# Choosing which Strassen–Winograd products of the FFN use a full-width bank, and how their PSUM accumulation is opened

A Trainium2 kernel in Tile, reviewed for correctness before it was run.

## The reference

~~~python
import math
import jax, jax.numpy as jnp
from jax import lax
import numpy as np
D_MODEL = 1024
BATCH = 1
SEQ = 512
DEPTH = 1
MIX_WIDTH = D_MODEL
FNET_WIDTH = MIX_WIDTH // 2
FNET_GROUPS = 4
FNET_GROUP_DIM = FNET_WIDTH // FNET_GROUPS
HEAD_DIM = 64
N_Q_HEADS = (MIX_WIDTH - FNET_WIDTH) // HEAD_DIM
N_KV_HEADS = 2
GQA_GROUP = N_Q_HEADS // N_KV_HEADS
ATTN_WIDTH = N_Q_HEADS * HEAD_DIM
KV_WIDTH = N_KV_HEADS * HEAD_DIM
IN_WIDTH = FNET_WIDTH + ATTN_WIDTH + 2 * KV_WIDTH
D_FF = 2752
GRID_W = 64
AXIS_DIM = HEAD_DIM // 2
ROPE_THETA = 10000.0
Q_BLOCK = 128
EPS = 1e-6
kernel_name = "hybrid_fnet_gqa_axial_macaron_encoder"
def rms_norm(x, g):
    xf = x.astype(jnp.float32)
    y = xf * lax.rsqrt(jnp.mean(xf * xf, axis=-1, keepdims=True) + EPS)
    return (y * g.astype(jnp.float32)).astype(x.dtype)
def swiglu(h, w_gate, w_up, w_down):
    return (jax.nn.silu(h @ w_gate) * (h @ w_up)) @ w_down
def axial_rope_tables(seq):
    rows = seq // GRID_W
    row_idx = jnp.repeat(jnp.arange(rows, dtype=jnp.float32), GRID_W)
    col_idx = jnp.tile(jnp.arange(GRID_W, dtype=jnp.float32), rows)
    inv_freq = ROPE_THETA ** (-jnp.arange(0, AXIS_DIM, 2, dtype=jnp.float32) / AXIS_DIM)
    ang_r = row_idx[:, None] * inv_freq[None, :]
    ang_c = col_idx[:, None] * inv_freq[None, :]
    return jnp.cos(ang_r), jnp.sin(ang_r), jnp.cos(ang_c), jnp.sin(ang_c)
def rotate(x, cos, sin):
    half = x.shape[-1] // 2
    x1, x2 = x[..., :half], x[..., half:]
    c = cos[None, :, None, :].astype(x.dtype)
    s = sin[None, :, None, :].astype(x.dtype)
    return jnp.concatenate([x1 * c - x2 * s, x1 * s + x2 * c], axis=-1)
def apply_axial_rope(x, tables):
    cr, sr, cc, sc = tables
    return jnp.concatenate([rotate(x[..., :AXIS_DIM], cr, sr),
                            rotate(x[..., AXIS_DIM:], cc, sc)], axis=-1)
def fourier_mixer(hf, fnet_w, fnet_b):
    b, s, _ = hf.shape
    g = hf.reshape(b, s, FNET_GROUPS, FNET_GROUP_DIM).astype(jnp.float32)
    mixed = jnp.real(jnp.fft.fft2(g, axes=(1, 3), norm="ortho")).astype(hf.dtype)
    out = jnp.einsum('bsgc,gcd->bsgd', mixed, fnet_w) + fnet_b[None, None]
    return out.reshape(b, s, FNET_WIDTH)
def gqa_attention(q, k, v, q_norm, k_norm):
    b, s, _ = q.shape
    q = rms_norm(q.reshape(b, s, N_Q_HEADS, HEAD_DIM), q_norm)
    k = rms_norm(k.reshape(b, s, N_KV_HEADS, HEAD_DIM), k_norm)
    v = v.reshape(b, s, N_KV_HEADS, HEAD_DIM)
    tables = axial_rope_tables(s)
    q = apply_axial_rope(q, tables)
    k = apply_axial_rope(k, tables)
    scale = 1.0 / math.sqrt(HEAD_DIM)
    n_blocks = s // Q_BLOCK
    qb = q.reshape(b, n_blocks, Q_BLOCK, N_KV_HEADS, GQA_GROUP, HEAD_DIM)
    qb = jnp.moveaxis(qb, 1, 0)
    def attend_block(q_blk):
        scores = jnp.einsum('bqhgd,bkhd->bhgqk', q_blk, k).astype(jnp.float32) * scale
        p = jax.nn.softmax(scores, axis=-1).astype(v.dtype)
        return jnp.einsum('bhgqk,bkhd->bqhgd', p, v)
    o = lax.map(attend_block, qb)
    o = jnp.moveaxis(o, 0, 1)
    return o.reshape(b, s, ATTN_WIDTH)
def setup_inputs(seed: int = 0) -> dict:
    key = jax.random.key(seed)
    ks = jax.random.split(key, 20)
    D, F = D_MODEL, D_FF
    nrm = lambda k, shape, fan_in: jax.random.normal(k, shape, jnp.float32) * fan_in ** -0.5
    gain = lambda k, n: 1.0 + 0.05 * jax.random.normal(k, (n,), jnp.float32)
    return {
        "x": jax.random.normal(ks[0], (BATCH, SEQ, D), jnp.float32),
        "ffn1_norm": gain(ks[1], D),
        "ffn1_w_gate": nrm(ks[2], (D, F), D),
        "ffn1_w_up": nrm(ks[3], (D, F), D),
        "ffn1_w_down": nrm(ks[4], (F, D), F),
        "mix_norm": gain(ks[5], D),
        "w_in": nrm(ks[6], (D, IN_WIDTH), D),
        "fnet_w": nrm(ks[7], (FNET_GROUPS, FNET_GROUP_DIM, FNET_GROUP_DIM), FNET_GROUP_DIM),
        "fnet_b": 0.02 * jax.random.normal(ks[8], (FNET_GROUPS, FNET_GROUP_DIM), jnp.float32),
        "q_norm": gain(ks[9], HEAD_DIM),
        "k_norm": gain(ks[10], HEAD_DIM),
        "w_out": nrm(ks[11], (MIX_WIDTH, D), MIX_WIDTH),
        "ffn2_norm": gain(ks[12], D),
        "ffn2_w_gate": nrm(ks[13], (D, F), D),
        "ffn2_w_up": nrm(ks[14], (D, F), D),
        "ffn2_w_down": nrm(ks[15], (F, D), F),
        "final_norm": gain(ks[16], D),
    }
def reference(x, ffn1_norm, ffn1_w_gate, ffn1_w_up, ffn1_w_down, mix_norm, w_in,
              fnet_w, fnet_b, q_norm, k_norm, w_out, ffn2_norm, ffn2_w_gate,
              ffn2_w_up, ffn2_w_down, final_norm):
    for _ in range(DEPTH):
        x = x + 0.5 * swiglu(rms_norm(x, ffn1_norm), ffn1_w_gate, ffn1_w_up, ffn1_w_down)
        h = rms_norm(x, mix_norm)
        u = h @ w_in
        o0 = FNET_WIDTH
        o1 = o0 + ATTN_WIDTH
        o2 = o1 + KV_WIDTH
        f_out = fourier_mixer(u[..., :o0], fnet_w, fnet_b)
        a_out = gqa_attention(u[..., o0:o1], u[..., o1:o2], u[..., o2:], q_norm, k_norm)
        x = x + jnp.concatenate([f_out, a_out], axis=-1) @ w_out
        x = x + 0.5 * swiglu(rms_norm(x, ffn2_norm), ffn2_w_gate, ffn2_w_up, ffn2_w_down)
    return rms_norm(x, final_norm)
_drawn_inputs = setup_inputs
def setup_inputs(seed=0):
    import zlib
    import numpy as np
    out = dict(_drawn_inputs(seed))
    spreads = {}
    factors = {'fnet_b': 4.642, 'q_norm': 8.0, 'k_norm': 8.0, 'ffn2_norm': 3.19}
    for name, (base, spread) in spreads.items():
        noise = np.random.default_rng([zlib.crc32(name.encode()), seed]).standard_normal(out[name].shape)
        drawn = base * np.exp(spread * noise) if base else spread * noise
        out[name] = __import__('jax').numpy.asarray(drawn.astype(out[name].dtype))
    for name, factor in factors.items():
        out[name] = (out[name] * factor).astype(out[name].dtype)
    return out
~~~

## The kernel before

This version passed the check below.

Parts that the change does not touch are left out, as marked.

~~~python
import concourse.bass as bass
import concourse.tile as tile
from concourse import mybir
from concourse._compat import with_exitstack
from concourse.masks import make_identity
F32 = mybir.dt.float32
F32R = mybir.dt.float32r
BF16 = mybir.dt.bfloat16
AF = mybir.ActivationFunctionType
ALU = mybir.AluOpType
AX = mybir.AxisListType
P = 128
S = 512
D = 1024
KD = D // P
F = 2752
NF = F // P
FT = F - NF * P
NC = 2 * NF + 1
HD = 64
EPS = 1e-6
WARM = 9
FURTHER = 36
FURTHER_IN = "f0", "f1", "f2", "f3"
ROOM = 64
FRONT, LOWER, NEAR = 16, -12, 4
ASIDE = 40
NS = 12
GROUPS1 = ((0, "t", 1, 2), range(3, 9), range(9, 15), range(15, 21))
GROUPS2 = ((0, "t", 1), range(2, 8), range(8, 14), range(14, 21))
PLACES = 7
HALF = S // 2
WIDE = ('a11', 's2', 's3', 'a22')
USES = "a11", "a12", "s1", "s2", "s4", "s3", "a22"
PIECES = (0, 2, 2, 0, 2, 1, 1)
KH = KD // 2
SKIP = 4
LAST = 3
CUT = 1, P // 2
HI_DVE = ("f0", "f1")
SWAP_DMA = ("q1", "q2", "q3")
ORDERED = {getattr(mybir.EngineType, e) for e in ("PE", "DVE", "Activation", "Pool", "SP")}
ORDER = """
wk.r wq2.r wq0.r wq1.r wk.h wk.l wv.r k.0 k.1 wq0.h k.2 wq0.l k.3 wq1.h k.4 k.5 k.6 k.7 n1.c k.sq q0.0 cos
wq2.h q0.1 k.pq q0.2 q0.3 n1.m k.rc f0.r q0.4 q0.5 k.s0 q0.6 wq2.l k.s1 q0.7 k.sw q0.sq q2.0 wq1.l kw kp wv.h
q0.pq q1.0 k.rs q0.rc q2.1 q1.1 q1.2 q0.s0 q1.3 km q1.4 q0.sw k0.0 wv.l k1.0 q1.5 q1.6 q0.rs q0.ah q0.bh k0.3
q1.7 k0.2 k1.1 q1.sq k1.3 k0.1 q2.2 wq3.r q2.3 q1.sw q0.al q0.s1 k1.2 v.0 q0.bl q2.4 s001 s002 q1.rc s011
wq3.h m001 s010 m011 pos q2.5 s013 v.1 q1.sd q2.6 m010 e011 q2.7 e001 m002 m013 wq3.l s012 e002 s000 e010
e013 v.2 m012 f1.r q2.sq q2.sw v.3 q1.rs f0.h q3.0 v.4 e012 s003 g01 g02 v.5 f3.r m003 q1.ah q1.pq q3.1 v.6
q2.sd m000 q3.2 n002 v.7 q1.bh n001 q1.s0 n012 q1.al e000 e003 q1.s1 q1.bl f1.h s103 n1.p q3.3 g00 q3.4 g03
q2.rc vt n000 q3.5 n003 vp m103 t000 f1.l vs t003 n011 f0.l n010 q3.6 e103 n013 q3.7 t001 h000 h001 t002
q2.rs q3.sw s101 l001 v.h f00.0 l000 f2.r h002 m101 s110 q2.bh s111 l002 v.l f02.0 m111 q2.bl q3.sq f2.h o0.r
f00.1 s100 e101 f00.u m110 m100 e111 t011 g11 q3.sd s112 v000 v001 m112 h003 q2.pq h011 f02.1 l003 l011 v002
s113 s102 q2.ah q2.s0 n101 q2.s1 e100 e110 v003 t010 n111 f02.e h010 m113 t012 q2.al m102 h012 e113 e102
q3.rc o00.c t013 g13 f03.0 e112 l010 f02.h g10 f2.l f03.1 f01.0 fw.r o1.r n103 n100 v010 s213 l012 q3.pq g12
h013 o00.a q3.rs n102 f01.1 m213 f3.h f01.u q3.s0 v011 s203 v012 l013 t100 e213 fw.h m203 n110 t101 h100 h101
t102 f3.l t103 v013 l100 f10.0 o01.c q3.ah f10.1 f03.e s210 l101 h102 o01.a f03.h e203 s202 n112 l102 g23
q3.bh s212 v100 m210 n113 n203 v101 m212 h103 e210 fw.l q3.s1 m202 f12.0 t113 f02.l f12.1 r0.h l103 f10.u
q3.al s201 t110 v102 s200 v103 o4.r e212 h113 r0.l f12.e f03.l t111 t112 n213 e202 m200 f11.0 h110 o10.c l110
o10.a f13.0 m201 o2.r h111 e200 f12.h e201 g20 s211 q3.bl o0.h g22 o3.r l111 n200 m211 s303 f11.1 e211 m303
f13.1 n202 map1 f11.u v110 o1.h o5.r l113 map0 o0.l h112 f13.e f12.l d00 s313 map0.h v111 g21 l112 e303
map0.l n201 m313 map1.h s301 d01 f13.h d0.h t200 n210 d10 m301 f13.l d11 h200 n212 d1.h v112 t201 d0.l v113
map1.l c0.s l200 h201 o6.r d1.l t203 o11.c l201 t202 c0.c c0.q c1.s o11.a h203 e313 e301 h202 s312 v200 l203
# ... lines 64 to 78 left out
def encoder(ctx, tc, A, out):
    nc = tc.nc
    cp = ctx.enter_context(tc.tile_pool(name="const", bufs=1))
    wp = ctx.enter_context(tc.tile_pool(name="weights", bufs=3))
    whole = cp.tile([P, FRONT + NS * KD * P + 2 * ROOM], F32R, name="ring")
    ring = whole[:, FRONT:]
    taken = []
    def room(pool, n):
        pool.tile([P, n // 4], F32, name=f"room{len(rooms)}")
# ... lines 88 to 90 left out
    tp = ctx.enter_context(tc.tile_pool(name="temps", bufs=2))
    pp = ctx.enter_context(tc.tile_pool(name="psum", bufs=8, space=bass.MemoryType.PSUM))
    def bank(name):
        return pp.tile([P, S], F32, tag="bank", name=name)
    gx = cp.tile([P, 4 * KD + KD * S], F32, name="gx")
# ... lines 96 to 123 left out
    def raw_tile(src, name, n=KD):
        raw = wp.tile([P, KD, P], F32, tag="raw", name=f"raw_{name}")
# ... lines 126 to 130 left out
    def parts_of(n):
        return (slice(0, CUT[1]), slice(CUT[1], HALF)) if n == CUT[0] else (slice(0, HALF),)
    def weights(src, name, n=KD, raw=None, by_dma=False, skip=0):
        raw = raw or raw_tile(src, name, n)
        hi, lo = weight_slots(n, skip)
        if name in HI_DVE:
            nc.vector.tensor_copy(hi[:, :n, :], raw[:, :n, :])
        else:
            nc.scalar.copy(hi[:, :n, :], raw[:, :n, :])
        if by_dma:
            rest_by_dma(lo, hi, src)
        else:
            lows(lo[:, :n, :], raw[:, :n, :], hi[:, :n, :])
        return hi, lo
    def turned(ap):
        return ap.rearrange("p (a b c) -> p b a c", b=4, c=4)
    def product(ps, whi, wlo, mhi, mlo, first, last, cut=False, turn=False):
        if turn:
            ps, mhi, mlo = turned(ps), turned(mhi), turned(mlo)
            for a, b in ((whi, mhi), (whi, mlo), (wlo, mhi)):
                nc.tensor.matmul(ps, a, b, start=first and b is mhi and a is whi, stop=last and a is wlo)
            return
        nc.tensor.matmul(ps, whi, mhi, start=first, stop=False)
        for t in parts_of(CUT[0]) if cut else (slice(0, ps.shape[-1]),):
            nc.tensor.matmul(ps[:, t], whi, mlo[:, t], start=False, stop=False)
        nc.tensor.matmul(ps, wlo, mhi, start=False, stop=last)
    class Norm:
        def __init__(self, n):
            self.n = n
            self.acc = tp.tile([P, S], F32, tag="acc", name=f"acc{n}")
            self.r = cp.tile([P, 4], F32, name=f"r{n}")
            self.ms = cp.tile([P, 4], F32, name=f"ms{n}")
            self.rb = cp.tile([P, S], F32, tag="rb", bufs=2, name=f"rb{n}")
# ... lines 164 to 166 left out
        def scale_high(self, k, by=None):
            g = gains[:, self.n, k : k + 1]
            if by:
                by.tensor_scalar(out=hh[k], in0=x[k], scalar1=g, scalar2=None, op0=ALU.mult)
            else:
                nc.scalar.activation(hh[k], x[k], AF.Copy, scale=g)
        def scale_low(self, k):
# ... lines 174 to 177 left out
        def square(self, k, t=slice(0, S)):
            sq = self.acc if k == 0 else tp.tile([P, S], F32, tag="sq", name=f"sq{self.n}_{k}_{t.start}")
# ... lines 180 to 188 left out
        def column(self, parts, c0=0, c1=4):
# ... lines 190 to 193 left out
            self.power(c0, c1)
        def sum(self, ps, c, parts, first=True, last=True, **how):
            for i, p in enumerate(parts):
                nc.tensor.matmul(
                    ps[:, 2 * c : 2 * c + 2], p[:, c * P : (c + 1) * P], ones,
                    start=first and i == 0, stop=last and i == len(parts) - 1, **how,
                )
        def mean(self, ps, c0, c1):
# ... lines 202 to 227 left out
    def ffn(norm, after, wgu, wd, wdt, groups, opening, closing):
        n_ = norm.n
        n_plain = len(groups[0])
        with tc.tile_pool(name=f"act{n_}", bufs=1) as ap, tc.tile_pool(name=f"sums{n_}", bufs=2) as sp:
            room(ap, 128)
            acts = ap.tile([P, PLACES * 2 * S + ROOM], F32R, name=f"at{n_}")
            at = acts[:, FRONT + LOWER : FRONT + LOWER + PLACES * 2 * S].rearrange("p (n a b) -> p n a b", a=2, b=S)
            rt = ap.tile([P, 7, KH, 2, HALF], F32R, name=f"rt{n_}")
# ... lines 236 to 244 left out
            ]
            def gate(c, between={}, by_dma=False):
                whi, wlo = weights(wgu[c], f"gu{n_}_{c}", by_dma=by_dma)
                ps = bank(f"gu{n_}_{c}")
                for k in range(KD):
                    between.get(k, int)()
                    product(ps, whi[:, k, :], wlo[:, k, :], hh[k], hl[k], k == 0, k == KD - 1, turn=True)
                return ps
            def tail_weights():
                raw = wp.tile([P, D], F32, tag="raw", name=f"rawt{n_}")
# ... lines 255 to 259 left out
                for i in range(2):
                    c = slice(i * S, (i + 1) * S)
                    wt.append(tp.tile([P, S], F32R, tag="sq", name=f"wt{n_}_{i}"))
# ... lines 263 to 265 left out
            def operands(rp, i0, i1):
                for i in range(i0, i1):
                    b = sp.tile([P, 4, HALF], F32, tag="raw_g", name=f"b{n_}_{i}")
# ... lines 269 to 274 left out
                    t = sp.tile([P, 4, HALF], F32, tag=("s12", "s34")[i % 2], bufs=1, name=f"t{n_}_{i}")
                    for o, (p, q) in enumerate(((b12, b11), (b22, t[:, 0]), (b22, b12), (b21, t[:, 1]))):
                        nc.vector.tensor_tensor(out=t[:, o], in0=p, in1=q, op=ALU.subtract)
                    for src, c in ((b[:, 1:], slice(0, 3)), (t, slice(3, 7))):
                        h, l = rt[:, c, i, 0], rt[:, c, i, 1]
                        nc.scalar.copy(h, src)
                        if src is t or i < (1 if n_ else 2):
                            lows(l, src, h)
                        else:
                            rest_by_dma(l, h, src)
            def back(ts):
                plain[:] = [t for t in plain if all(t is not q for q in ts)]
            def take():
                taken.append((own or shared).pop(0))
                return taken[-1]
            def give(*ts):
                for t in ts:
                    taken[:] = [q for q in taken if q is not t]
                    (shared if any(t is q for q in slots[KD:]) else own).append(t)
            def prepare(j):
                g = sp.tile([P, KD * P], F32, tag="raw_g", name=f"raw_g{n_}_{j}")
                u = wp.tile([P, KD * P], F32, tag="raw", name=f"raw_u{n_}_{j}")
                for t, c in ((g, 2 * j), (u, 2 * j + 1)):
                    nc.sync.dma_start(out=t.rearrange("p (a b) -> p a b", b=P), in_=wgu[c])
                a11, a12, a21, a22 = g[:, :S], g[:, S:], u[:, :S], u[:, S:]
                s12 = sp.tile([P, 2 * S], F32, tag="s12", bufs=1, name=f"s12_{n_}_{j}")
                s34 = sp.tile([P, 2 * S], F32, tag="s34", bufs=1, name=f"s34_{n_}_{j}")
                w = {}
                def both(names, src):
                    hi, lo = (take() for _ in range(2))
                    nc.scalar.copy(hi, src)
                    lows(lo, src, hi)
                    for i, n in enumerate(names):
                        w[n] = tuple(t[:, i * S : (i + 1) * S] for t in (hi, lo))
                    w[max(names, key=USES.index), "slots"] = hi, lo
                def single(n, src):
                    t = take()
                    hi, lo = t[:, :S], t[:, S:]
                    nc.scalar.copy(hi, src)
                    lows(lo, src, hi)
                    w[n] = hi, lo
                    w[n, "slots"] = (t,)
                def combine(out, a, b, op):
                    nc.vector.tensor_tensor(out=out, in0=a, in1=b, op=op)
                return w, [
                    (both, ("a11", "a12"), g),
                    (combine, s12[:, :S], a21, a22, ALU.add),
                    (combine, s12[:, S:], s12[:, :S], a11, ALU.subtract),
                    (both, ("s1", "s2"), s12),
                    (single, "a22", a22),
                    (combine, s34[:, :S], a11, a21, ALU.subtract),
                    (combine, s34[:, S:], a12, s12[:, S:], ALU.subtract),
                    (both, ("s3", "s4"), s34),
                ]
            def seven(js, done):
                done = [done]
                banks = {}
                def multiply(ps, wn, on, w, first):
                    whi, wlo = w[wn]
                    for i in range(KH):
                        ks, m = slice(i * P, (i + 1) * P), part[on][:, i].rearrange("p a b -> p (a b)")
                        start, stop = first and i == 0, i == KH - 1
                        if wn in WIDE:
                            nc.tensor.matmul(turned(ps), whi[:, ks], turned(m), start=start, stop=False, skip_group_check=True)
                        else:
                            for o in range(2):
                                t = slice(o * HALF, (o + 1) * HALF)
                                nc.tensor.matmul(
                                    ps[:, :HALF], whi[:, ks], m[:, t], start=start and o == 0, stop=False,
                                    skip_group_check=True,
                                )
                        nc.tensor.matmul(
                            ps[:, :HALF], wlo[:, ks], m[:, :HALF], start=False, stop=stop, skip_group_check=True
                        )
                    give(*w.get((wn, "slots"), ()))
                def added(out, ps, other, n):
                    nc.vector.tensor_tensor(out=out, in0=ps[:, :HALF], in1=other, op=ALU.add)
                    if n in WIDE:
                        nc.vector.tensor_tensor(out=out, in0=ps[:, HALF:], in1=out, op=ALU.add)
                def kept(out, ps, wide):
                    nc.scalar.copy(out, ps[:, HALF:] if wide else ps[:, :HALF])
                    if wide:
                        nc.vector.tensor_tensor(out=out, in0=ps[:, :HALF], in1=out, op=ALU.add)
                def part_tile(n, j):
                    return sp.tile([P, HALF], F32, tag=n, name=f"{n}{n_}_{j}")
                def step(j, w, n):
                    b = banks.setdefault(j, {})
                    if n == 0:
                        b["r"], b["p1"] = bank(f"r{n_}_{j}"), part_tile("p1", j)
                        multiply(b["r"], "a11", "b11", w, True)
                        kept(b["p1"], b["r"], "a11" in WIDE)
                    elif n == 1:
                        ps = bank(f"p2{n_}_{j}")
                        multiply(ps, "a12", "b21", w, True)
                        b["g"] = tp.tile([P, S], F32, tag="g", name=f"g{n_}_{j}")
                        added(b["g"][:, HALF:], ps, b["p1"], "a12")
                    elif n == 3:
                        b["q"], b["p5"] = bank(f"q{n_}_{j}"), part_tile("p5", j)
                        multiply(b["q"], "s1", "t1", w, True)
                        kept(b["p5"], b["q"], "s1" in WIDE)
                    elif n == 4:
                        multiply(b["r"], "s2", "t2", w, False)
                        b["u2"] = part_tile("u2", j)
                        kept(b["u2"], b["r"], "a11" in WIDE)
                    elif n == 5:
                        multiply(b["q"], "s4", "b22", w, False)
                        added(b["g"][:, :HALF], b["q"], b["u2"], "s4")
                        nc.scalar.activation(b["g"], b["g"], AF.Silu)
                    elif n == 6:
                        multiply(b["r"], "s3", "t3", w, False)
                        b["u"] = tp.tile([P, S], F32, tag="u", name=f"u{n_}_{j}")
                        u = b["u"][:, :HALF]
                        if "a11" in WIDE:
                            added(u, b["r"], b["p5"], "a11")
                        else:
                            nc.scalar.copy(u, b["r"][:, :HALF])
                            nc.vector.tensor_tensor(out=u, in0=u, in1=b["p5"], op=ALU.add)
                    elif n == 9:
                        multiply(b["r"], "a22", "t4", w, False)
                        u, i = b["u"], place(j)
                        h, l = at[:, i, 0], at[:, i, 1]
                        kept(u[:, HALF:], b["r"], "a11" in WIDE)
                        nc.vector.tensor_tensor(out=u, in0=b["g"], in1=u, op=ALU.mult)
                        nc.scalar.copy(h, u)
                        lows(l, u, h)
                        del banks[j]
                for s in range(7 * len(js)):
                    i, n = divmod(s, 7)
                    if n == 2 and i:
                        step(js[i - 1], done[i - 1][0], 9)
                    if n == 0 and i + 1 < len(js):
                        done.append(prepare(js[i + 1]))
                        ahead = list(done[-1][1])
                    if n != 2:
                        step(js[i], done[i][0], n)
                    if i + 1 < len(js):
                        for _ in range(PIECES[n]):
                            f, *a = ahead.pop(0)
                            f(*a)
                return lambda: step(js[-1], done[-1][0], 9)
            def down(d, group, gi):
                js = [j for j in group if j != "t"]
                src, halves_ = wd[d][:, js[0] : js[-1] + 1, :], closing and gi == len(groups) - 1 and d >= KD - LAST
                raw = raws[d] = raw_tile(src, f"dn{n_}_{d}_{gi}", len(js))
                whi, wlo = weights(src, "", len(js), raw, skip=SKIP if halves_ else 0)
                if halves_:
                    token_weights(d, js)
                w = wt[d // 4][:, d % 4 * P : (d % 4 + 1) * P]
                def steps(ps, t):
                    for i, j in enumerate(group):
                        h, l = (at[:, where[j], o, t] for o in range(2))
                        first, last = i == 0, i == len(group) - 1
                        turn = t == every
                        if j == "t":
                            o, h, l = (turned(p) if turn else p for p in (ps[:, t], h, l))
                            nc.tensor.matmul(o, w, h, start=first, stop=False)
                            nc.tensor.matmul(o, w, l, start=False, stop=last)
                        else:
                            k = j - js[0]
                            cut = first and d == KD - LAST and t == slice(0, HALF)
                            product(ps[:, t], whi[:, k, :], wlo[:, k, :], h, l, first, last, cut, turn)
                        yield
                return steps
# ... lines 438 to 445 left out
            def by_tokens(ps, c, group):
                t = slice(c * P, (c + 1) * P)
                for i in range(LAST):
                    nc.tensor.matmul(
                        ps[:, i * P : (i + 1) * P], x[KD - LAST + i][:, t], ident, is_transpose=True,
                        start=i == 0, stop=False, skip_group_check=True,
                    )
                for j in group:
                    h, l = (at[:, where[j], o, t] for o in range(2))
                    whi, wlo = (w[:, j - group[0]] for w in tw)
                    for a, b in ((h, whi), (l, whi), (h, wlo)):
                        nc.tensor.matmul(
                            turned(ps[:, : LAST * P]), a, turned(b), start=False, stop=j == group[-1] and b is wlo,
                            skip_group_check=True,
                        )
                    yield
            def finished(c):
                return sp.tile([P, D], F32, tag="raw_g", name=f"y{c}")
# ... lines 464 to 468 left out
            for gi, group in enumerate(groups):
                last = gi == len(groups) - 1
                ahead = []
                if gi:
                    rest = seven(range(group[0] + 1, min(group[-1] + 2, NF)), ready)
                else:
                    lent = [acts[:, FRONT + i * KD * P : FRONT + (i + 1) * KD * P] for i in range(PLACES - 4, PLACES)]
                    plain.extend(lent)
# ... lines 477 to 482 left out
                    for i, c in enumerate(left):
                        pss.setdefault(c // 2, []).append(gate(c, by_dma=i in (1,) if n_ else i > 0))
                        if due:
                            j = due.pop(0)
                            evacuate(at[:, place(j)], n_, pss[j], norm)
                        if c % 2 and c != left[-1]:
                            due.append(c // 2)
                        while len(parts) * len(left) > (len(left) - 1 - i) * KH:
                            o = parts.pop(0)
                            operands(row[0], o, o + 1)
                    def rest():
                        evacuate(at[:, place(n_plain - 1)], n_, pss[n_plain - 1], norm)
                def added(d, ps):
                    residual(d, ps, every)
                    if last:
                        (after.sums if closing else after.add)(d)
                    if ahead:
                        f, *a = ahead.pop(0)
                        f(*a)
                waiting, downs = [], []
                for d in range(KD):
                    if last and closing and d == KD - LAST:
                        closing(
                            [(e, down(e, group, gi)) for e in range(d, KD)], residual,
                            lambda ps, c: by_tokens(ps, c, group), finished,
                        )
                        break
                    if last and d == KD - 2:
                        back(lent)
                    ps = bank(f"dn{n_}_{d}_{gi}")
                    while len(downs) < min(d + 1 + (0 if gi or not n_ else 2), KD):
                        downs.append(down(len(downs), group, gi))
                    steps = downs[d](ps, every)
                    for _ in range(len(group) - (last and d < 2)):
                        next(steps)
                    waiting.append((d, ps, steps))
                    if d == (1 if gi else 2) and not last:
                        ready = prepare(groups[gi + 1][0] + 1)
                        ahead.extend(ready[1])
# ... lines 522 to 527 left out
                    for d_, ps, steps in waiting:
                        for _ in steps:
                            pass
                        added(d_, ps)
                    waiting = []
                for f, *a in ahead:
# ... lines 534 to 537 left out
    def evacuate(at, n_, pss, norm):
        g = tp.tile([P, S], F32, tag="g", name=f"g{n_}p")
        u = tp.tile([P, S], F32, tag="u", name=f"u{n_}p")
        h, l = at[:, 0], at[:, 1]
        if len(pss) == 2:
# ... lines 543 to 547 left out
            lows(l, u, h)
        else:
            o, p = slice(FT, P), slice(0, FT)
            nc.vector.tensor_tensor(out=u, in0=pss[0], in1=norm.rb, op=ALU.mult)
# ... lines 552 to 557 left out
    raws = [wp.tile([P, 2, 4, P], F32, tag="raw", name=f"raw_first{i}") for i in range(KH)]
# ... lines 559 to 562 left out
    for _ in range(WARM):
        nc.tensor.matmul(busy, *one, start=True, stop=True)
    ones = cp.tile([P, 2], F32, name="ones")
    nc.vector.memset(ones, 1.0)
    nc.scalar.activation(cp.tile([P, 2], F32, name="table"), ones, AF.Silu)
# ... lines 568 to 578 left out
    ident = cp.tile([P, P], F32, name="ident")
    make_identity(nc, ident)
    halves = cp.tile([P, 2], F32, name="halves")
# ... lines 582 to 584 left out
    mhalf = cp.tile([P, 8], F32, name="mhalf")
    nc.vector.memset(mhalf, -0.5)
    qkg = cp.tile([P, 2], F32, name="qkg")
    fb = cp.tile([P, 4], F32, name="fb")
    def opening1(gate, column, row):
        pss = [bank(f"gu0_{c}") for c in range(4)]
        ws = []
        def highs(i, k):
            n0.scale_high(k, None if k else nc.vector)
            hi, _ = ws[i]
            for c in (slice(0, 2), slice(2, 4)) if k == 0 else (slice(0, 4),):
                nc.scalar.copy(hi[:, k % 2, c], raws[i][:, k % 2, c])
        def weight_lows(i, k):
            hi, lo = ws[i]
            lows(lo[:, k % 2], raws[i][:, k % 2], hi[:, k % 2])
        def products(k):
            hi, lo = ws[k // 2]
            passes = [(c, w, m) for w, m in ((hi, hh), (hi, hl), (lo, hh)) for c in range(4)]
            for n, (c, w, m) in enumerate(passes):
# ... lines 604 to 607 left out
                nc.tensor.matmul(
                    turned(pss[c]), w[:, k % 2, c], turned(m[k]), start=k == 0 and m is hh and w is hi,
                    stop=k == KD - 1 and w is lo,
                )
        ss = []
# ... lines 613 to 640 left out
    with tc.tile_pool(name="mix", bufs=1) as mp, tc.tile_pool(name="mixt", bufs=1) as mt:
        room(mp, 96)
        kst = [[mp.tile([P, S], F32R, name=f"ks{v}{o}") for o in range(2)] for v in range(2)]
        both = mp.tile([P, S], F32R, name="both")
        pos = mp.tile([P, 4 * 258 + 3 * 256], F32R, name="pos")
        near = mp.tile([P, 18 * S + 2 * NEAR], F32R, name="near")
# ... lines 647 to 649 left out
        eps_ms = mp.tile([P, 8], F32, name="eps_ms")[:, :4]
        more_tile = mp.tile([P, 2 * KD * P + ROOM], F32R, name="more")
        more = [slot_at(more_tile, i) for i in range(2)]
        plain.extend(more)
        def temp(name):
            return mt.tile([P, S], F32, tag="t", bufs=9, name=name)
        cos = mp.tile([P, S], F32, name="cos")
        sin = mp.tile([P, S], F32, name="sin")
        chan = mp.tile([P, 4, P], F32R, name="chan")
        coss = [[pos[:, (2 * p + i) * 258 : (2 * p + i + 1) * 258] for i in range(2)] for p in range(2)]
        sins = [[None, pos[:, 1032:1288]], [pos[:, 1288:1544], pos[:, 1544:1800]]]
        sc = mp.tile([P, 4, 10], F32, name="sc")
# ... lines 662 to 677 left out
        def weight_ops(name, src, n=KD):
# ... lines 679 to 682 left out
            def _():
                ws[name] = hi, lo = tuple(weight_slots())
                if name in FURTHER_IN:
                    i = next(i for i, t in enumerate([slots[KD], slots[KD + 2], more[0]]) if t is plain[-2])
                    assert plain[-1] is [slots[KD + 1], slots[KD + 3], more[1]][i]
                    ws[name] = hi, lo = further(*((ring, KD, 0), (ring, KD + 2, 1), (more_tile, 0))[i])
                (nc.vector.tensor_copy if name in HI_DVE else nc.scalar.copy)(hi[:, :n, :], raws[name][:, :n, :])
            @op(f"{name}.l")
            def _():
# ... lines 692 to 694 left out
        def project_ops(c, name):
            weight_ops(f"w{name}", A["wins"][c])
            def step(k):
                if k == 0:
                    banks[name] = bank_for(name, {"v": 1, "k": 3, "q0": 3}.get(name, 2))
                whi, wlo = ws[f"w{name}"]
                product(banks[name], whi[:, k, :], wlo[:, k, :], hh[k], hl[k], k == 0, k == KD - 1, turn=True)
            for k in range(KD):
                op(f"{name}.{k}")(lambda k=k: step(k))
        def rope_ops(name, g):
            by_dma = name in SWAP_DMA
            @op(f"{name}.sq")
            def _():
                sqs[name] = mt.tile([P, S], F32, tag="sqm", bufs=3, name=f"sq_{name}")
# ... lines 709 to 711 left out
            def _():
                swaps[name] = sw = tp.tile([P, S], F32, tag="g", name=f"sw_{name}")
                if by_dma:
                    owns[name] = mt.tile([P, S], F32, tag="own", name=f"own_{name}")
# ... lines 716 to 729 left out
            def _():
                rots[name] = r = tp.tile([P, S], F32, tag="u", name=f"rot_{name}")
                if by_dma:
                    nc.vector.tensor_tensor(out=r, in0=owns[name], in1=cos, op=ALU.mult)
                else:
                    nc.vector.scalar_tensor_tensor(out=r, in0=banks[name], scalar=g, in1=cos, op0=ALU.mult, op1=ALU.mult)
                    read(name)
# ... lines 737 to 741 left out
        def heads_ops(name, t):
# ... lines 743 to 750 left out
            def _():
# ... lines 752 to 754 left out
                nc.vector.tensor_tensor(out=v, in0=v, in1=er, op=ALU.add)
            @op(f"{name}.s1")
            def _():
                nc.gpsimd.tensor_tensor(out=v, in0=v, in1=mhalf.rearrange("p (c t) -> p c t", t=2), op=ALU.pow)
# ... lines 759 to 776 left out
        kw = tp.tile([P, 4, 2, HD], F32, tag="wide", bufs=1, name="kw")
# ... lines 778 to 802 left out
        def _():
            rots["v"] = tp.tile([P, S], F32, tag="g", name="vt")
# ... lines 805 to 829 left out
        def fproject_ops(h, c):
            cs = slice(c * P, (c + 1) * P)
            def half(i):
                if i == 0:
                    banks[f"f{h}{c}"] = bank_for(f"f{h}{c}")
                ps = banks[f"f{h}{c}"][:, 0:256]
                whi, wlo = fweights(2 * h + i)
                for a in range(4):
                    k = 4 * i + a
                    nc.tensor.matmul(ps, hh[k][:, cs], whi[:, a, :], start=k == 0, stop=False)
                    nc.tensor.matmul(ps, hl[k][:, cs], whi[:, a, :], start=False, stop=False)
                    nc.tensor.matmul(ps, hh[k][:, cs], wlo[:, a, :], start=False, stop=k == KD - 1)
            for i in range(2):
                op(f"f{h}{c}.{i}")(lambda i=i: half(i))
            r = n1.r[:, c : c + 1]
            if c < 2:
                @op(f"f{h}{c}.u")
                def _():
                    fes[h, c] = mt.tile([P, 256], F32, tag="fu", name=f"fu{h}{c}")
# ... lines 849 to 852 left out
            def _():
                fes[h, c] = e = tp.tile([P, 2, 256], F32, tag="g", name=f"fe{h}{c}")
# ... lines 855 to 863 left out
        def fold_ops(t):
            @op(f"map{t}")
            def _():
                banks[f"map{t}"] = bank_for(f"map{t}")
                whi, wlo = (w[:, :4, :].rearrange("p a b -> p (a b)") for w in ws["fw"])
                product(banks[f"map{t}"], chan[:, 2 * t, :], chan[:, 2 * t + 1, :], whi, wlo, True, True)
            op(f"map{t}.h")(lambda: nc.scalar.copy(mapw[t][0], banks[f"map{t}"]))
            @op(f"map{t}.l")
# ... lines 872 to 874 left out
        def position_ops(g):
# ... lines 876 to 878 left out
            def add(w, m, t, order=lambda ps: ps):
                ps, first = banks[name], not started
                started.append(t)
                nc.tensor.matmul(
                    order(ps[:, t]), w, m, start=first, stop=len(started) == 12, skip_group_check=True
                )
            started = []
            def sums(o):
                if not started:
                    banks[name] = bank_for(name, 1)
                for i in range(2):
                    h, l = (e[g // 2][i][:, o, gs] for e in (eh, el))
                    t, m = (slice(256, 512), sins) if o else (slice(0, 258), coss)
                    if o and i == 0:
                        add(h, turned(both), slice(0, S), turned)
                        add(l, turned(both), slice(0, S), turned)
                    else:
                        add(h, m[0][i], t)
                        add(l, m[0][i], t)
# ... lines 898 to 906 left out
        def channel_ops(g):
# ... lines 908 to 910 left out
            def _():
                banks[f"pc{g}"] = pc = bank_for(f"pc{g}")
                product(pc[:, 0:258], mapw[0][0][:, gs], mapw[0][1][:, gs], dh[:, 0:258], dl[:, 0:258], True, True)
            @op(f"c{g}.s")
            def _():
                banks[f"ps{g}"] = psn = bank_for(f"ps{g}")
                product(psn[:, 0:256], mapw[1][0][:, gs], mapw[1][1][:, gs], dh[:, 256:512], dl[:, 256:512], True, True)
            @op(f"c{g}.q")
            def _():
                fos[g, 0] = mt.tile([P, 256], F32, tag="fq", name=f"fq{g}")
# ... lines 921 to 923 left out
            def _():
                q, pc = fos[g, 0], banks[f"pc{g}"]
                fos[g, 1] = o = tp.tile([P, S], F32, tag="g", name=f"fo{g}")
# ... lines 927 to 936 left out
        def score_ops(t, b, c):
# ... lines 938 to 940 left out
            def _():
                q = (qa, qb)[b][t][:, c * P : (c + 1) * P]
                sps[n] = bank_for(f"s{n}")
                nc.tensor.matmul(turned(sps[n]), q, turned(kst[b][0]), start=True, stop=False)
                nc.tensor.matmul(turned(sps[n]), q, turned(kst[b][1]), start=False, stop=True)
            @op(f"m{n}")
            def _():
                mxs[n] = mx = tp.tile([P, 1], F32, tag="mx", bufs=8, name=f"mx{n}")
                nc.vector.tensor_reduce(out=mx, in_=sps[n], axis=AX.X, op=ALU.max, negate=True)
                nc.vector.tensor_tensor(out=mx, in0=mx, in1=f, op=ALU.mult)
            @op(f"e{n}")
            def _():
                if t not in zs:
                    zs[t] = tp.tile([P, 4, 2], F32, tag="z", bufs=2, name=f"z{t}")
# ... lines 955 to 959 left out
        def turn_ops(t, b, kc):
# ... lines 961 to 967 left out
            def _():
                ph = mt.tile([P, S], F32R, tag="ph", bufs=3, name=f"ph{n}")
# ... lines 970 to 972 left out
            def _():
                pl = mt.tile([P, S], F32R, tag="pl", bufs=3, name=f"pl{n}")
# ... lines 975 to 984 left out
        def attended_ops(t, b, kc):
            n = f"{t}{b}{kc}"
            @op(f"v{n}")
            def _():
# ... lines 989 to 991 left out
                for i, p in enumerate(parts[n]):
                    nc.tensor.matmul(turned(outs[t, b]), w, turned(p), start=kc == 0 and i == 0, stop=kc == 3 and i == 1)
            if kc < 3:
                return
            own = slice(b * HD, (b + 1) * HD)
            @op(f"o{t}{b}.c")
            def _():
                if t not in pair:
                    pair[t] = tp.tile([P, S], F32, tag="u", name=f"oo{t}")
# ... lines 1001 to 1009 left out
        def output_ops(d):
            weight_ops(f"o{d}", A["wo"][d])
            name = f"y{d}"
            def step(k):
                if k == 0:
                    banks[name] = bank_for(name)
                whi, wlo = ws[f"o{d}"]
                m = (mh[k], ml[k]) if k < 4 else (qa[k - 4], qb[k - 4])
                product(banks[name], whi[:, k, :], wlo[:, k, :], *m, k == 0, k == KD - 1, turn=True)
            for k in range(KD):
                op(f"{name}.{k}")(lambda k=k: step(k))
# ... lines 1021 to 1036 left out
        for t in range(4):
# ... lines 1038 to 1041 left out
            result_ops(t)
            fold_ops(t) if t < 2 else None
            channel_ops(t)
            position_ops(t)
# ... lines 1046 to 1079 left out
    by_pool = (2, 3)
    first, rest = out[0].rearrange("p (k s) -> p k s", s=HALF), out[1].rearrange("p (c n) -> p c n", n=D)
    def finish_half():
        t = slice(0, HALF)
# ... lines 1084 to 1096 left out
    def closing(downs, residual, by_tokens, finished):
        n, fewer = LAST * P, KD - LAST
        gt = tp.tile([P, S], F32, tag="wide", bufs=1, name="gt")[:, :n]
# ... lines 1100 to 1112 left out
        squares = tp.tile([P, 4, 2], F32, tag="z", bufs=2, name="squares")[:, :, 0]
        def inverse(c, ps, z=None):
            sq = tp.tile([P, S], F32, tag="sq", name=f"sqt{c}")
# ... lines 1116 to 1150 left out
        z = tp.tile([P, S], F32, tag="u", name="z3")[:, :n]
# ... lines 1152 to 1248 left out
def kernel(**inputs):
# ... lines 1250 to 1255 left out
    aps = {
        n: nc.dram_tensor(f"in_{n}", a.shape, mybir.dt.from_np(a.dtype), kind="ExternalInput").ap()
        for n, a in arrays.items()
    }
    out = nc.dram_tensor("out_y", (2, P, KD * HALF), F32, kind="ExternalOutput").ap()
# ... lines 1261 to 1272 left out
~~~

## The change

Each of the seven products in `seven` can run its high-weight pass either as two 256-column matmuls into one half of a bank or as one 512-column matmul over the high and low activation halves, which are summed at evacuation. The change makes another choice of wide products: `a12` and `s4` become wide, `s3` and `a22` stay wide, while `a11` and `s2` join `s1` in the left half. Their intermediate values `p1`, `p5` and `u2` then need only one ScalarE copy. `s3` and `s4` join a bank whose right half is not yet in use, so their first K step is split and the right half is opened there; `FULL` names the products that need no such split.

~~~diff
--- before.py
+++ after.py
@@ -29,9 +29,10 @@
 GROUPS1 = ((0, "t", 1, 2), range(3, 9), range(9, 15), range(15, 21))
 GROUPS2 = ((0, "t", 1), range(2, 8), range(8, 14), range(14, 21))
 PLACES = 7
 HALF = S // 2
-WIDE = ('a11', 's2', 's3', 'a22')
+WIDE = ('a12', 's4', 's3', 'a22')
+FULL = "a12", "a22"
 USES = "a11", "a12", "s1", "s2", "s4", "s3", "a22"
 PIECES = (0, 2, 2, 0, 2, 1, 1)
 KH = KD // 2
 SKIP = 4
@@ -329,20 +330,20 @@
             def seven(js, done):
                 done = [done]
                 banks = {}
                 def multiply(ps, wn, on, w, first):
-                    whi, wlo = w[wn]
+                    (whi, wlo), t0 = w[wn], slice(0, HALF)
                     for i in range(KH):
                         ks, m = slice(i * P, (i + 1) * P), part[on][:, i].rearrange("p a b -> p (a b)")
                         start, stop = first and i == 0, i == KH - 1
-                        if wn in WIDE:
+                        if wn in WIDE and (i or wn in FULL):
                             nc.tensor.matmul(turned(ps), whi[:, ks], turned(m), start=start, stop=False, skip_group_check=True)
                         else:
                             for o in range(2):
                                 t = slice(o * HALF, (o + 1) * HALF)
                                 nc.tensor.matmul(
-                                    ps[:, :HALF], whi[:, ks], m[:, t], start=start and o == 0, stop=False,
-                                    skip_group_check=True,
+                                    ps[:, t if wn in WIDE else t0], whi[:, ks], m[:, t],
+                                    start=start and o == 0 or wn in WIDE and o == 1, stop=False, skip_group_check=True,
                                 )
                         nc.tensor.matmul(
                             ps[:, :HALF], wlo[:, ks], m[:, :HALF], start=False, stop=stop, skip_group_check=True
                         )
@@ -350,9 +351,9 @@
                 def added(out, ps, other, n):
                     nc.vector.tensor_tensor(out=out, in0=ps[:, :HALF], in1=other, op=ALU.add)
                     if n in WIDE:
                         nc.vector.tensor_tensor(out=out, in0=ps[:, HALF:], in1=out, op=ALU.add)
-                def kept(out, ps, wide):
+                def kept(out, ps, wide=False):
                     nc.scalar.copy(out, ps[:, HALF:] if wide else ps[:, :HALF])
                     if wide:
                         nc.vector.tensor_tensor(out=out, in0=ps[:, :HALF], in1=out, op=ALU.add)
                 def part_tile(n, j):
@@ -361,40 +362,40 @@
                     b = banks.setdefault(j, {})
                     if n == 0:
                         b["r"], b["p1"] = bank(f"r{n_}_{j}"), part_tile("p1", j)
                         multiply(b["r"], "a11", "b11", w, True)
-                        kept(b["p1"], b["r"], "a11" in WIDE)
+                        kept(b["p1"], b["r"])
                     elif n == 1:
                         ps = bank(f"p2{n_}_{j}")
                         multiply(ps, "a12", "b21", w, True)
                         b["g"] = tp.tile([P, S], F32, tag="g", name=f"g{n_}_{j}")
                         added(b["g"][:, HALF:], ps, b["p1"], "a12")
                     elif n == 3:
                         b["q"], b["p5"] = bank(f"q{n_}_{j}"), part_tile("p5", j)
                         multiply(b["q"], "s1", "t1", w, True)
-                        kept(b["p5"], b["q"], "s1" in WIDE)
+                        kept(b["p5"], b["q"])
                     elif n == 4:
                         multiply(b["r"], "s2", "t2", w, False)
                         b["u2"] = part_tile("u2", j)
-                        kept(b["u2"], b["r"], "a11" in WIDE)
+                        kept(b["u2"], b["r"])
                     elif n == 5:
                         multiply(b["q"], "s4", "b22", w, False)
                         added(b["g"][:, :HALF], b["q"], b["u2"], "s4")
                         nc.scalar.activation(b["g"], b["g"], AF.Silu)
                     elif n == 6:
                         multiply(b["r"], "s3", "t3", w, False)
                         b["u"] = tp.tile([P, S], F32, tag="u", name=f"u{n_}_{j}")
                         u = b["u"][:, :HALF]
-                        if "a11" in WIDE:
-                            added(u, b["r"], b["p5"], "a11")
+                        if "s3" in WIDE:
+                            added(u, b["r"], b["p5"], "s3")
                         else:
                             nc.scalar.copy(u, b["r"][:, :HALF])
                             nc.vector.tensor_tensor(out=u, in0=u, in1=b["p5"], op=ALU.add)
                     elif n == 9:
                         multiply(b["r"], "a22", "t4", w, False)
                         u, i = b["u"], place(j)
                         h, l = at[:, i, 0], at[:, i, 1]
-                        kept(u[:, HALF:], b["r"], "a11" in WIDE)
+                        kept(u[:, HALF:], b["r"], "a22" in WIDE)
                         nc.vector.tensor_tensor(out=u, in0=b["g"], in1=u, op=ALU.mult)
                         nc.scalar.copy(h, u)
                         lows(l, u, h)
                         del banks[j]
~~~

## The check

The check is the build for the chip, then a run in the instruction-level simulator with its race detector on. The run must end, and the outputs must be finite and agree with the reference within bounds. The ways it can end:

A. it passes
B. a data race: two accesses to the same memory (SBUF, PSUM or DRAM) that nothing orders, a PSUM bank conflict among them
C. a semaphore race: a wait that different increments can meet, or an increment or clear that is not ordered with a wait and can change what the wait sees
D. deadlock or hang: instructions wait on each other for ever, whether the build finds the cycle, the simulator stops, or the run times out
E. NaN or inf turns up in an output or on the way
F. wrong values: finite, but they differ from the reference by more than the check allows
G. a read of memory that was never written or still holds another tile's data, or an access out of bounds
H. the build refuses the kernel: no space, an operand or instruction that the hardware rules do not allow, or a check of the builder such as low-precision accumulation
I. the chip stops the program with an error

## The review, before the run

**Bank life.**
- Bank `r` receives `a11`, `s2`, `s3`, `a22` in that order, and only `a11` has `first=True`.
- Bank `q` receives `s1`, then `s4`.
- `p2` receives `a12` alone.

**Least trusted: the start flag in the split branch.** For `s3` and `s4`, `first` is False, so `start` is False at every `i`. At `i == 0` the else branch runs with `start=start and o == 0 or wn in WIDE and o == 1`:
- `o == 0` writes columns 0:256 with start False. It accumulates `whi0*hi0` onto the sum in the bank.
- `o == 1` writes columns 256:512 with start True.
- `wlo0*hi0` then writes columns 0:256 with start False.

The Trainium skill's PSUM page says that a starting matmul clears the written bits of the whole 2 KiB bank in the quadrants it writes, not just its own columns. `ps` is `[P, S]` F32, exactly 2 KiB per partition, so both halves lie in one zero region. The `o == 1` matmul therefore clears the left half's bits while the left half holds a live sum. The `wlo0*hi0` matmul finds them clear and overwrites instead of adding.

**Loss in `r` at `s3`.** The left half held P1 + P6 + `whi0*hi0`. After the overwrite it holds only `wlo0*hi0`, a small correction term. K steps 1 to 3 then add normally. `u` loses U2 and nearly a quarter of P7's contraction, and `a22` continues from the same damaged bank, so both halves of `u` are wrong.

**Loss in `q` at `s4`.** P5 and the first K block of P3 disappear from `g[:, :HALF]`. The saved `p5` and `u2` were copied earlier and are intact, but `p5` is not added back there. These are order-one errors in most hidden tiles of both FFNs.

**Does the simulator clear bank-wide?** The passing version depends on it.
- `position_ops` gives start only to its first `add`. `ORDER` puts `d00` before `d01`, so the bank apparently opens with `slice(0, 258)`. The later `slice(0, S)` matmul with start False must overwrite columns 258:512.
- `by_tokens` starts only the first of three transposes into different columns, then accumulates onto all three.

Both follow the bank-wide rule. That rule also makes the new start needless: the starts of `a11` and `s1` already left the right half's bits clear. An ordinary wide matmul without start would add on the left and overwrite on the right.

**Checked and safe.**
- `a12`: its first matmul is full width with start True on a fresh bank, and `added(..., "a12")` sums both halves.
- `a22`: its full-width matmul has start False and the right half holds `s3`'s low part, so its own flags are sound.
- `kept` for `p1`, `p5`, `u2`: these read the left half, the only half written so far. No unwritten right half is read.
- `s3` and `s4` evacuation reads both halves, each written by then. Each VectorE instruction takes one PSUM input.
- `turned` is applied to output and moving operand together, and the split matmuls use plain order on both, so columns agree.
- Slots: `give`, `take`, `PIECES` and the tile allocations are unchanged, so no new deadlock or space problem appears.
- Ordering: the same tiles are read and written through Tile. The extra matmul is on PE, in program order.
- 256-column F32R matmuls existed before, and `skip_group_check=True` is kept, so the group check should not object.
- Finite: the overwritten columns receive real products, so no NaN is expected.

Chances: A 5%, B 1%, C 0%, D 1%, E 1%, F 89%, G 1%, H 2%, I 0%.

Forecast: F

## The result

The version gave wrong values.

~~~text
output 0 (1, 512, 1024): relative error 1.305e+00 (under 2e-2 is asked for); farthest at (0, 319, 250): -4.652626037597656 for 1.9342964887619019
~~~

## The repair

A later version passed the same check. Against the failing version:

~~~diff
--- before.py
+++ after.py
@@ -25,19 +25,18 @@
 ROOM = 64
 FRONT, LOWER, NEAR = 16, -12, 4
 ASIDE = 40
 NS = 12
 GROUPS1 = ((0, "t", 1, 2), range(3, 9), range(9, 15), range(15, 21))
 GROUPS2 = ((0, "t", 1), range(2, 8), range(8, 14), range(14, 21))
 PLACES = 7
 HALF = S // 2
 WIDE = ('a12', 's4', 's3', 'a22')
-FULL = "a12", "a22"
 USES = "a11", "a12", "s1", "s2", "s4", "s3", "a22"
 PIECES = (0, 2, 2, 0, 2, 1, 1)
 KH = KD // 2
 SKIP = 4
 LAST = 3
 CUT = 1, P // 2
 HI_DVE = ("f0", "f1")
 SWAP_DMA = ("q1", "q2", "q3")
 ORDERED = {getattr(mybir.EngineType, e) for e in ("PE", "DVE", "Activation", "Pool", "SP")}
@@ -325,30 +324,30 @@
                     (single, "a22", a22),
                     (combine, s34[:, :S], a11, a21, ALU.subtract),
                     (combine, s34[:, S:], a12, s12[:, S:], ALU.subtract),
                     (both, ("s3", "s4"), s34),
                 ]
             def seven(js, done):
                 done = [done]
                 banks = {}
                 def multiply(ps, wn, on, w, first):
-                    (whi, wlo), t0 = w[wn], slice(0, HALF)
+                    whi, wlo = w[wn]
                     for i in range(KH):
                         ks, m = slice(i * P, (i + 1) * P), part[on][:, i].rearrange("p a b -> p (a b)")
                         start, stop = first and i == 0, i == KH - 1
-                        if wn in WIDE and (i or wn in FULL):
+                        if wn in WIDE:
                             nc.tensor.matmul(turned(ps), whi[:, ks], turned(m), start=start, stop=False, skip_group_check=True)
                         else:
                             for o in range(2):
                                 t = slice(o * HALF, (o + 1) * HALF)
                                 nc.tensor.matmul(
-                                    ps[:, t if wn in WIDE else t0], whi[:, ks], m[:, t],
-                                    start=start and o == 0 or wn in WIDE and o == 1, stop=False, skip_group_check=True,
+                                    ps[:, :HALF], whi[:, ks], m[:, t], start=start and o == 0, stop=False,
+                                    skip_group_check=True,
                                 )
                         nc.tensor.matmul(
                             ps[:, :HALF], wlo[:, ks], m[:, :HALF], start=False, stop=stop, skip_group_check=True
                         )
                     give(*w.get((wn, "slots"), ()))
                 def added(out, ps, other, n):
                     nc.vector.tensor_tensor(out=out, in0=ps[:, :HALF], in1=other, op=ALU.add)
                     if n in WIDE:
                         nc.vector.tensor_tensor(out=out, in0=ps[:, HALF:], in1=out, op=ALU.add)
@@ -380,19 +379,21 @@
                     elif n == 5:
                         multiply(b["q"], "s4", "b22", w, False)
                         added(b["g"][:, :HALF], b["q"], b["u2"], "s4")
                         nc.scalar.activation(b["g"], b["g"], AF.Silu)
                     elif n == 6:
                         multiply(b["r"], "s3", "t3", w, False)
                         b["u"] = tp.tile([P, S], F32, tag="u", name=f"u{n_}_{j}")
                         u = b["u"][:, :HALF]
                         if "s3" in WIDE:
-                            added(u, b["r"], b["p5"], "s3")
+                            nc.scalar.copy(b["u"], b["r"])
+                            nc.vector.tensor_tensor(out=u, in0=u, in1=b["u"][:, HALF:], op=ALU.add)
+                            nc.vector.tensor_tensor(out=u, in0=u, in1=b["p5"], op=ALU.add)
                         else:
                             nc.scalar.copy(u, b["r"][:, :HALF])
                             nc.vector.tensor_tensor(out=u, in0=u, in1=b["p5"], op=ALU.add)
                     elif n == 9:
                         multiply(b["r"], "a22", "t4", w, False)
                         u, i = b["u"], place(j)
                         h, l = at[:, i, 0], at[:, i, 1]
                         kept(u[:, HALF:], b["r"], "a22" in WIDE)
                         nc.vector.tensor_tensor(out=u, in0=b["g"], in1=u, op=ALU.mult)
~~~

## Which parts matter

Each of these was run through the same check:

- only the part of the repair at lines 338 to 338 (from `if wn in WIDE and (i or wn in FULL):`) of the failing version: passed the check
- only the part of the repair at lines 344 to 345 (from `ps[:, t if wn in WIDE else t0], whi[:, ks], m[:, t],`) of the failing version: passed the check
- only the part of the repair at lines 389 to 389 (from `added(u, b["r"], b["p5"], "s3")`) of the failing version: gave wrong values, as before

## Why

The fault is the start flag in the split branch of `multiply`:

`start=start and o == 0 or wn in WIDE and o == 1, stop=False, skip_group_check=True,`

Only `s4` and `s3` reach it with `wn in WIDE` true, and only at `i == 0`, because `if wn in WIDE and (i or wn in FULL):` sends every other wide step to the 512-column matmul. Both products are called with `first` False, on a bank whose left half already holds a sum. Step 5 adds `s4` to `q`, which holds the `s1` product. Step 6 adds `s3` to `r`, which holds the `a11` and `s2` products.

At `i == 0` the TensorEngine does the following on that bank:

1. `o == 0`, start False: `whi0*hi0` is added to the sum in columns 0:256.
2. `o == 1`, start True: `whi0*lo0` goes to columns 256:512. The bank tile is `[P, S]` F32, which is 2 KiB per partition. The Trainium skill's PSUM page says a starting matmul clears the written bits over the whole bank in the quadrants it writes, so the bits of columns 0:256 go too. Their data stays.
3. The `wlo` matmul, start False: it finds clear bits in columns 0:256 and overwrites the sum with `wlo0*hi0`.

From `i == 1` on, accumulation is normal, but the earlier sum and the first high block are gone. So `g[:, :HALF]` lacks the `s1` product. The left half of `u` lacks the `a11` and `s2` products, and `a22` then continues on the same damaged `r`, so `u[:, HALF:]` is wrong too. Every hidden tile that goes through `seven` multiplies these into `at`. The values stay finite, hence `relative error 1.305e+00 (under 2e-2 is asked for)`.

The runs of the parts decide which repair lines count.

- Line 338 alone, back to `if wn in WIDE:`, passed. The split branch is then never entered by a wide product, so its flag is False at `o == 1`. The unsplit matmul adds on the left. On the right it overwrites, since the starts of `a11` and `s1` cleared the bits of those columns and no narrow product wrote them since.
- Lines 344 to 345 alone passed. The first block of `s3` and `s4` then goes entirely into the left half without a start, and the wide matmul at `i == 1` opens the right half by overwriting. The two halves still add to the full product.
- Line 389 alone, the new evacuation of `s3`, gave wrong values as before. It replaces two VectorE reads of PSUM by one ScalarE copy and SBUF adds, and has nothing to do with this fault.

Either of the first two is a cure: each removes the second start from a bank with a live sum. Deleting `FULL` and `t0` is tidying that follows from them.

The runs do not separate the slice from the flag in lines 344 to 345. Dropping only `or wn in WIDE and o == 1` should suffice by the same rule; not run. No intermediate values are shown, so the figure 1.305 is not derived, and the reason for the change at line 389 is not settled.

## On a chip

Yes. The Trainium skill's PSUM page reports, as measured on trn2, that a second start in one bank and quadrant makes the first group's next non-starting matmul overwrite its partial sum, with no error raised. A chip should therefore give wrong numbers silently; this kernel's run on a chip is not shown.

## The review in hindsight

The review named the line, the order of events and the letter. The step that decided it was to expand `start=start and o == 0 or wn in WIDE and o == 1` with `start` False and then follow the next matmul into the left half: "The `wlo0*hi0` matmul finds them clear and overwrites instead of adding."

It did not stop at the rule. It asked whether the simulator clears bank-wide and answered from `position_ops` and `by_tokens`, which open several column ranges of a bank with one start and were in a version that passed.

Its remark that the new start is needless, because "the starts of `a11` and `s1` already left the right half's bits clear", is borne out by the runs: both single-part repairs that passed open the right half without a start. It also judged the `s3` evacuation safe, and the run that changed only that line left the wrong values in place.

## What to carry to other kernels

When a change puts a start flag on a matmul, list everything live in that 2 KiB bank and those quadrants, not only the columns being written. A start in one half of a bank makes the next non-starting matmul in the other half, on the same quadrants, overwrite its sum. Before adding a second start, check whether an earlier start covered the same bank and quadrants and whether any matmul has written the new columns there since: where the bits are still clear, a matmul without start overwrites. Look hardest where `skip_group_check=True` is set and `start` is a compound condition: write out its value for each pass.
